# A change to a kernel

A Trainium2 kernel in Tile. Each change is traced through the code before it is run; then its result is given, and at the end why.

## The inputs

From the reference program:

~~~python
D_MODEL = 1024
BATCH = 1
SEQ = 256
DEPTH = 2
CTX_LEN = 256
GRID_W = 64
HEAD_DIM = 64
N_Q_HEADS = 4
N_KV_HEADS = 2
Q_PER_KV = N_Q_HEADS // N_KV_HEADS
Q_W = N_Q_HEADS * HEAD_DIM
KV_W = N_KV_HEADS * HEAD_DIM
FOURIER_GROUPS = 4
FOURIER_GROUP_W = 64
F_W = FOURIER_GROUPS * FOURIER_GROUP_W
N_BRANCH = 4
BRANCH_W = 256
IN_W = 3 * (Q_W + 2 * KV_W) + F_W + N_BRANCH * D_MODEL
Q_BLOCK = 128
WINDOW = 128
NA_KH_MAX = 8
NA_KW = 16
ROPE_THETA = 10000.0
N_EXPERTS = 16
EXPERT_FF = 1024
EC_CAPACITY = 2
N_MOD = 6
DN_ALPHA = (2 * DEPTH) ** 0.25
DN_BETA = (8 * DEPTH) ** -0.25
LN_EPS = 1e-6
RMS_EPS = 1e-6
NEG_INF = -1e30
kernel_name = "hybrid_gated_mixers_ec_moe_dit"
_drawn_inputs = setup_inputs
def setup_inputs(seed: int = 0) -> dict:
    key = jax.random.key(seed)
    ks = jax.random.split(key, 22)
    L, D, E, F = DEPTH, D_MODEL, N_EXPERTS, EXPERT_FF
    def nrm(k, shape, s):
        return jax.random.normal(k, shape, jnp.float32) * s
    return {
        "x": nrm(ks[0], (BATCH, SEQ, D), 1.0),
        "c": nrm(ks[1], (BATCH, D), 1.0),
        "ctx": nrm(ks[2], (BATCH, CTX_LEN, D), 1.0),
        "c_ctx": nrm(ks[3], (D,), 1.0),
        "w_mod": nrm(ks[4], (L, D, N_MOD * D), 0.5 * D ** -0.5),
        "b_mod": nrm(ks[5], (L, N_MOD * D), 0.02),
        "w_in": nrm(ks[6], (L, D, IN_W), D ** -0.5),
        "qk_gain": 1.0 + nrm(ks[7], (L, 2, HEAD_DIM), 0.1),
        "sink_logit": nrm(ks[8], (L, N_Q_HEADS), 0.5),
        "na_rpb": nrm(ks[9], (L, N_Q_HEADS, 2 * NA_KH_MAX - 1, 2 * NA_KW - 1), 0.5),
        "w_branch": nrm(ks[10], (L, N_BRANCH, BRANCH_W, D), DN_BETA * BRANCH_W ** -0.5),
        "w_out": nrm(ks[11], (L, D, D), DN_BETA * D ** -0.5),
        "ln1_g": 1.0 + nrm(ks[12], (L, D), 0.1),
        "ln1_b": nrm(ks[13], (L, D), 0.02),
        "w_router": nrm(ks[14], (L, D, E), D ** -0.5),
        "w_gate": nrm(ks[15], (L, E, D, F), D ** -0.5),
        "w_up": nrm(ks[16], (L, E, D, F), D ** -0.5),
        "w_down": nrm(ks[17], (L, E, F, D), DN_BETA * F ** -0.5),
        "ln2_g": 1.0 + nrm(ks[18], (L, D), 0.1),
        "ln2_b": nrm(ks[19], (L, D), 0.02),
    }
def setup_inputs(seed=0):
    import zlib
    import numpy as np
    out = dict(_drawn_inputs(seed))
    spreads = {}
    factors = {'ctx': 8.0,
     'c_ctx': 4.642,
     'b_mod': 8.0,
     'qk_gain': 8.0,
     'sink_logit': 171.72,
     'na_rpb': 8.0}
    for name, (base, spread) in spreads.items():
        noise = np.random.default_rng([zlib.crc32(name.encode()), seed]).standard_normal(out[name].shape)
        drawn = base * np.exp(spread * noise) if base else spread * noise
        out[name] = __import__('jax').numpy.asarray(drawn.astype(out[name].dtype))
    for name, factor in factors.items():
        out[name] = (out[name] * factor).astype(out[name].dtype)
    return out
~~~

## The kernel

This version passes the check below. Parts that the changes do not touch are left out, as marked.

~~~python
import math
from collections import deque
from contextlib import ExitStack, contextmanager
import concourse.bass as bass
import concourse.tile as tile
from concourse import mybir
from concourse._compat import with_exitstack
F32 = mybir.dt.float32
F32R = mybir.dt.float32r
AF = mybir.ActivationFunctionType
OP = mybir.AluOpType
AX = mybir.AxisListType.X
PSUM = bass.MemoryType.PSUM
D = 1024
S = 256
L = 2
NE = 16
CAP = 32
FF = 1024
NA = 2 * 8 - 1
NB = 2 * 16 - 1
ALPHA = (2 * L) ** 0.25
EPS = 1e-6
GATE0 = 1792
MIX = {"a": (0, 512), "f": (512, 256), "c": (768, 512), "d": (1280, 512)}
BR = {"a": 0, "f": 1, "c": 2, "d": 3}
CONST_COLS = {}
# ... lines 28 to 32 left out
N_CONST = _o
# ... lines 34 to 75 left out
def trunk(ctx: ExitStack, tc: tile.TileContext, x, c, ctx_in, c_ctx, w_mod, b_mod, w_in, qk_gain,
# ... lines 77 to 79 left out
    V, A, G, T = nc.vector, nc.scalar, nc.gpsimd, nc.tensor
    ctx.enter_context(tc.manual_schedule(engines={mybir.EngineType.SP, mybir.EngineType.Pool}))
    one = ctx.enter_context(tc.tile_pool(name="one", bufs=1))
    pool = ctx.enter_context(tc.tile_pool(name="pool", bufs=1))
    psum = ctx.enter_context(tc.tile_pool(name="psum", bufs=1, space=PSUM))
    N_RAW, N_W8, N_T2 = 4, 7, 7
    N4 = {"b4": 10, "p": 2, "pt": 2}
    def raw_t(shape):
        return pool.tile(shape, F32, name="raw", tag="raw", bufs=N_RAW)
    def w8(shape, dt=F32):
        return pool.tile(shape, dt, name="w8", tag="w8", bufs=N_W8)
    def b4(shape, tag="b4", dt=F32):
        return pool.tile(shape, dt, name=tag, tag=tag, bufs=N4[tag])
    def big(shape, tag, dt=F32):
        return pool.tile(shape, dt, name=tag, tag=tag, bufs=1)
    def t2(shape, dt=F32):
        return pool.tile(shape, dt, name="t2", tag="t2", bufs=N_T2)
    def st(shape, dt=F32):
        return pool.tile(shape, dt, name="st", tag="st", bufs=11)
    def ps_mm(shape=(128, 512)):
        return psum.tile(list(shape), F32, name="mm", tag="mm", bufs=4)
    def ps_t(shape=(128, 512)):
        return psum.tile(list(shape), F32, name="pt", tag="pt", bufs=2)
    def ps_s():
        return psum.tile([128, 2, 512], F32, name="ps", tag="ps", bufs=1)
    def bcast_row(ap, n):
        return bass.AP(tensor=ap.tensor, offset=ap.offset, ap=[[0, 128], [1, n]])
    idsel = one.tile([128, 144], F32, name="idsel")
# ... lines 108 to 112 left out
    cst = one.tile([128, N_CONST], F32, name="cst")
    def const(n):
        a, b = CONST_COLS[n]
        return cst[:, a:b]
# ... lines 117 to 120 left out
    ones = one.tile([128, 128], F32, name="ones")
    V.memset(ones, 1.0)
    neg_half = one.tile([128, 8], F32, name="nhalf")
    V.memset(neg_half, -0.5)
    c_st = one.tile([128, 8, 38], F32, name="c_st")
    V.memset(c_st, 0.0)
    bT, modT, lnT = [], [], []
    for l in range(L):
        bT.append(one.tile([128, 48], F32, name=f"bT{l}"))
        modT.append(one.tile([128, 12, 4, 2], F32, name=f"modT{l}"))
        lnT.append(one.tile([128, 4, 8], F32, name=f"lnT{l}"))
    affp = one.tile([128, 2, 2, NE], F32, name="affp")
    def load_bias(l):
        bsrc = t2([48, 128])
        G.dma_start(bsrc, b_mod[l].rearrange("(k p) -> k p", p=128))
        p = ps_t([128, 48])
        T.transpose(p, bsrc, ident[0:48, 0:48])
        V.tensor_copy(bT[l], p)
        lsrc = t2([32, 128])
        for n, v in enumerate((ln1_g, ln1_b, ln2_g, ln2_b)):
            G.dma_start(lsrc[8 * n:8 * n + 8], v[l].rearrange("(k p) -> k p", p=128))
        p = ps_t([128, 32])
        T.transpose(p, lsrc, ident[0:32, 0:32])
        V.tensor_copy(lnT[l].rearrange("p n k -> p (n k)"), p)
    def silu_c():
        e = t2([16, 128])
        A.activation(e, csrc, AF.Exp, scale=-1.0)
        V.tensor_scalar(e, e, 1.0, None, op0=OP.add)
        V.reciprocal(e, e)
        V.tensor_mul(e, e, csrc)
        p = ps_t([128, 2, 8])
        T.transpose(p.rearrange("p j k -> p (j k)"), e, ident[0:16, 0:16])
        V.tensor_copy(c_st[:, :, 6:8].rearrange("p k j -> p j k"), p)
    RAW = {}
    def mod_raw(l, ch):
        out_ = []
        for hf in range(2):
            def go(t, hf=hf):
                nc.sync.dma_start(t, w_mod[l, hf * 512:hf * 512 + 512, ch * 512:ch * 512 + 512]
                                  .rearrange("(k p) n -> p k n", p=128))
            out_.append((("mod", l, ch, hf), [128, 4, 512], go))
        return out_
# ... lines 163 to 177 left out
    def mod_acc(l, ch):
        q, grp = ch % 4, ch // 4
        if (l, "acc") not in mrows:
            mrows[l, "acc"] = ps_mm()
        p = mrows[l, "acc"]
        for r in range(2):
            for g in range(4):
                kt = 4 * r + g
                T.matmul(p[g * 32:g * 32 + 32, :], c_st[:, kt, 6 - 2 * q:38 - 2 * q], RAW["mod", l, ch, r][:, g, :],
                         start=q == 0 and r == 0, stop=q == 3 and r == 1)
    def mod_fin(l, grp):
        mrows[l, grp] = t2([128, 512])
        A.activation(mrows[l, grp], mrows[l, "acc"], AF.Copy)
        mod_tr(l, grp)
    def mod_tr(l, grp):
        p = ps_t([128, 4, 8])
        for g in range(4):
            T.matmul(p[:, g], mrows[l, grp][:, g * 128:g * 128 + 128], sel[:, 0:8], start=True, stop=True)
        mt = modT[l][:, 4 * grp:4 * grp + 4]
        V.tensor_tensor(mt, p.rearrange("p g (q j) -> p q g j", j=2),
                        bT[l][:, grp * 16:grp * 16 + 16].rearrange("p (q g) -> p q g", g=4).unsqueeze(3)
                        .to_broadcast([128, 4, 4, 2]), op=OP.add)
        for ch in (2, 3, 8, 9):
            if ch // 4 == grp:
                V.tensor_scalar(modT[l][:, ch], modT[l][:, ch], 1.0, None, op0=OP.add)
    AB = {}
    def affine(l, half):
        ab = one.tile([128, 2, 8, 2], F32, name=f"ab{l}{half}")
        sh, sc_ = (modT[l][:, 2 * m:2 * m + 2].rearrange("p c g j -> p (c g) j") for m in (3 * half, 3 * half + 1))
        if l == 0 and half == 0:
            V.tensor_copy(ab[:, 0], sc_)
            V.tensor_copy(ab[:, 1], sh)
        else:
            g_, b_ = (lnT[l][:, 0], lnT[l][:, 1]) if half else (lnT[l - 1][:, 2], lnT[l - 1][:, 3])
            V.tensor_tensor(ab[:, 0], sc_, g_.unsqueeze(2).to_broadcast([128, 8, 2]), op=OP.mult)
            V.tensor_tensor(ab[:, 1], sc_, b_.unsqueeze(2).to_broadcast([128, 8, 2]), op=OP.mult)
            V.tensor_tensor(ab[:, 1], ab[:, 1], sh, op=OP.add)
        AB[l, half] = ab
    def mod_a(l, half, kt, j):
        return AB[l, half][:, 0, kt, j:j + 1]
    def mod_b(l, half, kt, j):
        return AB[l, half][:, 1, kt, j:j + 1]
    gbc = {}
    def g_bcast(l, m, j):
        t = b4([128, D])
        gbc[l, m, j] = t
        for n in range(2):
            p = ps_mm()
            for g in range(4):
                T.matmul(p[:, g * 128:g * 128 + 128],
                         modT[l][:, 2 * m + n, g, j:j + 1].to_broadcast([128, 128]), ident,
                         start=True, stop=True)
            A.activation(t[:, n * 512:n * 512 + 512], p, AF.Copy)
    def in_raw(l, m):
# ... lines 232 to 234 left out
            def go(t):
                nc.sync.dma_start(t, w_in[l, :, c0:c0 + n].rearrange("(k p) n -> p k n", p=128))
            return [(("in", l, m, 0), [128, 8, 256], go)]
        for hf in range(2):
            def go(t, hf=hf):
                nc.sync.dma_start(t, w_in[l, hf * 512:hf * 512 + 512, c0:c0 + n]
                                  .rearrange("(k p) n -> p k n", p=128))
            res.append((("in", l, m, hf), [128, 4, 512], go))
        return res
    def gate_raw(l, i, dp):
        c0 = GATE0 + i * D + dp * 256
        def go(t):
            nc.sync.dma_start(t, w_in[l, :, c0:c0 + 256].rearrange("(k p) n -> p k n", p=128))
        return (("gate", l, i, dp), [128, 8, 256], go)
    def wb_raw(l, i):
        def go(t):
            nc.sync.dma_start(t, w_branch[l, i].rearrange("(k p) n -> p k n", p=128))
        return (("wb", l, i), [128, 2, D], go)
    def wo_raw(l, n, hf):
        def go(t):
            nc.sync.dma_start(t, w_out[l, hf * 512:hf * 512 + 512, n * 512:n * 512 + 512]
                              .rearrange("(k p) n -> p k n", p=128))
        return (("wo", l, n, hf), [128, 4, 512], go)
    def ex_raw(l, e, kind, q):
        w = {"g": w_gate, "u": w_up, "d": w_down}[kind]
        rows = w[l, e, q * 256:q * 256 + 256, :].rearrange("(k p) n -> p k n", p=128)
        def go(t):
            if isinstance(t, list):
                for k in range(2):
                    nc.sync.dma_start(t[k], rows[:, k])
            else:
                nc.sync.dma_start(t, rows)
        return (("ex", l, e, kind, q), [128, 2, D], go)
    def ex_w(l, e, kind, k):
        t = RAW["ex", l, e, kind, k // 2]
        return t[k % 2] if isinstance(t, list) else t[:, k % 2]
    def load_h():
        st_["h"] = []
        for t in range(4):
            h = b4([128, D], "pt" if t % 2 else "p")
            src = x[0] if t < 2 else ctx_in[0]
            nc.sync.dma_start(h, src[(t % 2) * 128:(t % 2) * 128 + 128, :])
            st_["h"].append(h)
    events = []
    def ev(fn, raws=(), lead=None):
        events.append((fn, list(raws)))
    split_done = {}
    tail = {}
    @contextmanager
    def inorder(*engines):
        with ExitStack() as es:
            for e in engines:
                if e in tail:
                    es.enter_context(tc.issue_after(tail[e]))
            start = len(nc.cur_bb.bb.instructions)
            yield
        for i in nc.cur_bb.bb.instructions[start:]:
            if i.engine in engines:
                tail[i.engine] = i
    def split(key, src, alloc):
        shape = list(src.shape)
        hi, lo = alloc(shape), alloc(shape)
        with inorder(mybir.EngineType.Activation):
            A.activation(hi, src, AF.Copy)
        V.tensor_tensor(lo, src, hi.bitcast(F32), op=OP.subtract)
        split_done[key] = (hi, lo)
    def ws(shape):
        return b4(shape, dt=F32R)
    def wbs(shape, dt=F32R):
        return pool.tile(shape, dt, name="wbs", tag="wbs", bufs=4)
    st_ = {}
    flags = set()
    def main(fn, *args):
        with inorder(mybir.EngineType.PE):
            return fn(*args)
    def small_loads(l):
        gq = pool.tile([128, 2, 64], F32, name="gq", tag="gq")
        G.dma_start(gq, bass.AP(tensor=qk_gain.tensor, offset=qk_gain.offset + l * 128, ap=[[0, 128], [1, 128]]))
        snk = pool.tile([128, 2, 4], F32, name="snk", tag="snk")
        G.dma_start(snk[:, 0], bass.AP(tensor=sink_logit.tensor, offset=sink_logit.offset + l * 4, ap=[[0, 128], [1, 4]]))
        V.tensor_scalar(snk[:, 1], snk[:, 0], 8.0, None, op0=OP.mult)
        wr = one.tile([128, 25, NE], F32, name="wr", tag="wr")
        end = 8 + 8 * (L - l)
        G.memset(wr[:, end:end + 1], 0.0)
        G.dma_start(wr[:, 0:8], w_router[l].rearrange("(k p) e -> p k e", p=128))
        st_["small"] = {"gq": gq, "snk": snk, "wr": wr}
    def layer(l):
        last = l == L - 1
        NT = 2 if last else 4
        NTOK = NT * 128
        hs = st_.get("h")
        loc = {}
        def ut_alloc():
            loc["uh"] = [w8([128, 4, 512], F32R) for _ in range(2)]
            loc["ul"] = [w8([128, 4, 512], F32R) for _ in range(2)]
# ... lines 330 to 342 left out
        def uh(kt, a, b):
            return loc["uh"][kt // 4][:, kt % 4, a:b]
        def ul(kt, a, b):
            return loc["ul"][kt // 4][:, kt % 4, a:b]
# ... lines 347 to 384 left out
        def post_alloc(m):
            qk[m] = (big([128, 4, 512], "q8", F32R), big([128, 3, 512], "k8", F32R))
            vv[m] = pool.tile([128, 4, 128], F32, name="v", tag="v", bufs=1)
        def rope(src, t, nh):
            b = t2([128, 6, 64])[:, 0:nh]
            cb = cos_t[:, t].unsqueeze(1).to_broadcast([128, nh, 64])
            s4 = src.rearrange("p h (f b d) -> p h f b d", f=2, b=2)
            b4_ = b.rearrange("p h (f b d) -> p h f b d", f=2, b=2)
            sn = sin_t[:, t].rearrange("p (f b d) -> p f b d", f=2, b=2)
            for blk in range(2):
                V.tensor_tensor(b4_[:, :, :, blk], s4[:, :, :, 1 - blk],
                                sn[:, :, blk].unsqueeze(1).to_broadcast([128, nh, 2, 16]), op=OP.mult)
            V.tensor_tensor(src, src, cb, op=OP.mult)
            V.tensor_tensor(src, src, b, op=OP.add)
# ... lines 399 to 453 left out
        def br_alloc(m):
            br[BR[m]] = w8([128, 2, 2, NTOK], F32R)
        def br_out(m, src, kv, ts):
            hi, lo = br[BR[m]][:, 0, kv, ts], br[BR[m]][:, 1, kv, ts]
            A.activation(hi, src, AF.Copy)
            V.tensor_tensor(lo, src, hi.bitcast(F32), op=OP.subtract)
        def scores(m, u):
            qT, kT = qk[m]
            s = ps_s()
            def qk_mm(dst, h, t, k0, k1):
                kv = h // 2
                r = slice(64 * kv, 64 * kv + 64)
                ts = slice(t * 128, t * 128 + 128)
                T.matmul(dst, qT[:, h, ts], kT[:, kv, k0:k1], start=True, stop=False)
                T.matmul(dst, qT[r, h, ts], kT[r, 2, k0:k1], start=False, stop=True)
            nm, rs = st([128, 8]), st([128, 8])
            P = b4([128, 2, 512], "p")
# ... lines 471 to 515 left out
        def p_tr(m, u):
            P = loc["P", m, u]
# ... lines 518 to 557 left out
        def units():
            us = [("lat", t, kv) for t in range(2) for kv in range(2)]
            if not last:
                us += [("ctx", t) for t in (2, 3)]
            return us
        def fourier_a(s):
            g = loc["g"]
            AS = b4([128, 2, 512])
            for ct in range(2):
                p = ps_t()
                for t in range(2):
                    T.matmul(p, g[:, 2 * s + t, ct * 128:ct * 128 + 128], cs_t[:, t], start=t == 0, stop=t == 1)
                (A.activation(AS[:, ct], p, AF.Copy) if ct else V.tensor_copy(AS[:, ct], p))
            loc["as", s] = AS
        def fourier_b(s):
            AS = loc["as", s]
            o = ps_t([128, 2, 256])
            for ct in range(2):
                T.matmul(o[:, ct], const("cc"), AS[:, ct, 0:256], start=True, stop=False)
                T.matmul(o[:, ct], const("sc"), AS[:, ct, 256:512], start=False, stop=True)
            br_out("f", o, slice(0, 2), slice(s * 256, s * 256 + 256))
        mg = {}
        def gate_mm(i, dt):
            hi, lo = split_done["gate", l, i, dt]
            p = ps_mm([128, NTOK])
            n = 0
            for kt in range(8):
                for ww, uu in ((hi, uh), (lo, uh), (hi, ul)):
                    T.matmul(p, ww[:, kt], uu(kt, 0, NTOK), start=n == 0, stop=n == 23)
                    n += 1
            loc["gp"] = p
        def prod_mm(i, dt):
            hi, lo = split_done["wb", l, i, dt // 2]
            o = (dt % 2) * 128
            p = ps_mm([128, NTOK])
            n = 0
            for k in range(2):
                for ww, j in ((hi, 0), (lo, 0), (hi, 1)):
                    T.matmul(p, ww[:, k, o:o + 128], br[i][:, j, k], start=n == 0, stop=n == 5)
                    n += 1
            return p
        def gate_post(i, dt, gp, pp):
            e = t2([128, NTOK])
            A.activation(e, gp, AF.Tanh, scale=0.5)
            q = 1024 // NTOK
            if i == ORDER[0]:
                if dt % q == 0:
                    mg[dt // q] = b4([128, q, NTOK])
                V.scalar_tensor_tensor(mg[dt // q][:, dt % q], e, 1.0, pp, op0=OP.add, op1=OP.mult)
            else:
                V.scalar_tensor_tensor(e, e, 1.0, pp, op0=OP.add, op1=OP.mult)
                m = mg[dt // q][:, dt % q]
                G.tensor_tensor(m, m, e, op=OP.add)
        def merged_split(hf):
            q = 1024 // NTOK
            if hf == 0 or not last:
                loc["m", hf] = w8([128, 8 if last else 4, NTOK], F32R), w8([128, 8 if last else 4, NTOK], F32R)
            for k in range(4):
                dt = 4 * hf + k
                hi, lo = merged(dt)
                src = mg[dt // q][:, dt % q]
                A.activation(hi, src, AF.Copy, scale=0.5)
                V.scalar_tensor_tensor(lo, src, 0.5, hi.bitcast(F32), op0=OP.mult, op1=OP.subtract)
            if hf:
                flags.add(("merged", l))
        def merged(dt):
            return [m[:, dt if last else dt % 4] for m in loc["m", 0 if last else dt // 4]]
        def ln_rows(key, g_, b_):
            t = (b4([128, D]), b4([128, D]))
            G.dma_start(t[0], bcast_row(g_, D))
            G.dma_start(t[1], bcast_row(b_, D))
            loc[key] = t
        def residual(dst, z, key):
            g_, b_ = loc[key]
            V.scalar_tensor_tensor(dst, z, ALPHA, g_, op0=OP.mult, op1=OP.mult)
            V.scalar_tensor_tensor(dst, b_, ALPHA, dst, op0=OP.mult, op1=OP.add)
        def y_mm(n, t):
            p = ps_mm()
            k = 0
            for kt in range(8):
                hi, lo = split_done["wo", l, n, kt // 4]
                mh, ml = merged(kt)
                ts = slice(t * 128, t * 128 + 128)
                for aa, bb in ((mh, hi), (mh, lo), (ml, hi)):
                    T.matmul(p, aa[:, ts], bb[:, kt % 4], start=k == 0, stop=k == 23)
                    k += 1
            return p
        def y_post(n, t, p):
            h = st_["h"][t]
            s = slice(n * 512, n * 512 + 512)
            tmp = wbs([128, 512], F32)
            V.tensor_tensor(tmp, p, gbc[l, 2, t // 2][:, s], op=OP.mult)
            if l == 0:
                V.scalar_tensor_tensor(h[:, s], h[:, s], ALPHA, tmp, op0=OP.mult, op1=OP.add)
            else:
                V.tensor_tensor(h[:, s], h[:, s], tmp, op=OP.add)
            if n == 0:
                loc["bn", t] = st([128, 2, 6])
            V.bn_stats(loc["bn", t][:, n], h[:, s])
        def ln_stats(bn):
            ag = st([128, 4])
            V.bn_aggr(ag[:, 0:2], bn)
            V.tensor_scalar(ag[:, 2:3], ag[:, 1:2], EPS, None, op0=OP.add)
            G.tensor_tensor(ag[:, 3:4], ag[:, 2:3], neg_half[:, 0:1], op=OP.pow)
            return ag[:, 0:1], ag[:, 3:4]
        def normalise(h, bn):
            mu, rstd = ln_stats(bn)
            V.tensor_scalar(h, h, mu, rstd, op0=OP.subtract, op1=OP.mult)
        NS = NT // 2
        def route_weights():
            wr, red = loc["wr"], t2([128, 2, NS, 2, NE])
            for s in range(NS):
                wa = wr[:, 8 + 8 * s:16 + 8 * s]
                sc_, sh = (AB[l, 1][:, i, :, s:s + 1].to_broadcast([128, 8, NE]) for i in range(2))
                V.tensor_tensor(wa, wr[:, 0:8], sc_, op=OP.mult)
                tmp = t2([128, 8, NE])
                V.tensor_tensor(tmp, wr[:, 0:8], sh, op=OP.mult)
                for i, w in enumerate((wa, tmp)):
                    V.tensor_reduce(red[:, 0, s, i], w.rearrange("p k e -> p e k"), axis=AX, op=OP.add)
            p = ps_t([128, NS, 2, NE])
            T.matmul(p, ones, red[:, 0], start=True, stop=True)
            A.activation(red[:, 1, :, 0], p[:, :, 0], AF.Copy, scale=-1.0)
            A.activation(red[:, 1, :, 1], p[:, :, 1], AF.Copy)
            loc["rc"] = red
        def route(t):
            h = st_["h"][t]
            s = t // 2
            mu, rstd = ln_stats(loc["bn", t])
            p = ps_mm([128, 128])
            u = b4([128, 8, 128])
            for hf in range(2):
                pt = ps_t([128, 4, 128])
                for k in range(4):
                    T.transpose(pt[:, k], h[:, (4 * hf + k) * 128:(4 * hf + k) * 128 + 128], ident)
                dst = u[:, 4 * hf:4 * hf + 4]
                (A.activation(dst, pt, AF.Copy) if hf else V.tensor_copy(dst, pt))
            V.tensor_scalar(h, h, mu, rstd, op0=OP.subtract, op1=OP.mult)
            for kt in range(8):
                g, w = kt % 4, 8 + 8 * s + kt
                T.matmul(p[g * 32:g * 32 + 32], loc["wr"][:, w:w + 2].rearrange("p k e -> p (k e)"), u[:, kt],
                         start=kt < 4, stop=kt >= 4)
            part = t2([128, 128])
            A.activation(part, p, AF.Copy)
            lg = ps_t([128, NE])
            T.matmul(lg, part, sel, start=True, stop=True)
            rc = loc["rc"][:, 1, s]
            sm, e, z = st([128, 4]), st([128, NE]), st([128, NE])
            V.scalar_tensor_tensor(z, rc[:, 0], mu, lg, op0=OP.mult, op1=OP.add)
            V.scalar_tensor_tensor(z, z, rstd, rc[:, 1], op0=OP.mult, op1=OP.add)
            V.tensor_reduce(sm[:, 0:1], z, axis=AX, op=OP.max, negate=True)
            A.activation(e, z, AF.Exp, bias=sm[:, 0:1], accum_out=sm[:, 1:2])
            V.reciprocal(sm[:, 2:3], sm[:, 1:2])
            V.tensor_scalar(affp[:, t % 2, s], e, sm[:, 2:3], None, op0=OP.mult)
        def choose_rows(s):
            p = ps_t([NE, 256])
            for t in range(2):
                T.transpose(p[:, t * 128:t * 128 + 128], affp[:, t, s], ident)
            cur = t2([NE, 256])
            V.tensor_copy(cur, p)
            loc["cur", s] = cur
        def choose_top(s):
            cur = loc["cur", s]
            m8 = st([NE, 8])
            for r in range(CAP // 8):
                V.max(m8, cur)
                V.match_replace(cur, m8, cur, -1.0)
            V.tensor_scalar(cur, cur, -1.0, None, op0=OP.is_equal)
        def choose_slots(s):
            cur = loc["cur", s]
            p = ps_t([128, 2, NE])
            for t in range(2):
                T.transpose(p[:, t], cur[:, t * 128:t * 128 + 128], ident[0:NE, 0:NE])
            mk = pool.tile([128, 2, NE], F32, name="mk", tag="mk", bufs=2)
            V.tensor_copy(mk, p)
            p = ps_t([128, 2, NE])
            T.matmul(p[:, 0], const("tri"), mk[:, 0], start=True, stop=True)
            T.matmul(p[:, 1], ones, mk[:, 0], start=True, stop=False)
# ... lines 735 to 737 left out
        W = 32 * NS
        def onehot(gr, s):
            if s == 0:
                loc["oh", gr] = t2([128, NS, 2, 4, 32])
            for t in range(2):
                V.tensor_tensor(loc["oh", gr][:, s, t],
                                loc["mk", s][:, t, 4 * gr:4 * gr + 4].unsqueeze(2).to_broadcast([128, 4, 32]),
                                const("iota").unsqueeze(1).to_broadcast([128, 4, 32]), op=OP.is_equal)
        def gather(gr, s, pr):
            if s == 0 and pr == 0:
                loc["xs", gr] = [b4([128, 4, 4, W]) for g in range(2)]
                loc["rows"] = big([128, NS, 2, 512], "q8")
            xs = loc["xs", gr]
            es = slice(2 * pr, 2 * pr + 2)
            aside = NS == 2 and gr == s == pr == 0
            pg = ps_mm() if gr == 0 and pr == 0 else ps_s()[:, 0]
            for t in range(2):
                for n in range(2):
                    T.matmul(pg[n * 64:n * 64 + 64], loc["oh", gr][:, s, t, es].rearrange("p e c -> p (e c)"),
                             st_["h"][2 * s + t][:, n * 512:n * 512 + 512], start=t == 0, stop=t == 1)
            rows = loc["rows"][:, s, pr]
            if aside:
                A.activation(rows, pg, AF.Copy)
            else:
                V.tensor_copy(rows[:, 0:256], pg[:, 0:256])
                A.activation(rows[:, 256:512], pg[:, 256:512], AF.Copy)
            p = (ps_mm if gr == 0 and pr == 0 else ps_t)([128, 4, 2, 2, 32])
            for q in range(4):
                T.transpose(p[:, q].rearrange("p n e c -> p (n e c)"), rows[:, q * 128:q * 128 + 128], ident)
            for n in range(2):
                for q in range(4):
                    kt = 4 * n + q
                    dst = xs[n][:, q, es, s * 32:s * 32 + 32]
                    if q % 2 or aside:
                        A.activation(dst, p[:, q, n], AF.Identity, scale=mod_a(l, 1, kt, s), bias=mod_b(l, 1, kt, s))
                    else:
                        V.tensor_scalar(dst, p[:, q, n], mod_a(l, 1, kt, s), mod_b(l, 1, kt, s),
                                        op0=OP.mult, op1=OP.add)
        def scat_mat(gr):
            ow = t2([128, NS, 2, 4, 32])
            for s in range(NS):
                for t in range(2):
                    G.tensor_tensor(ow[:, s, t], loc["oh", gr][:, s, t],
                                    affp[:, t, s, 4 * gr:4 * gr + 4].unsqueeze(2).to_broadcast([128, 4, 32]),
                                    op=OP.mult)
            p = ps_t([128, NS, 2, 128])
            for s in range(NS):
                for t in range(2):
                    T.transpose(p[:, s, t], ow[:, s, t].rearrange("p e c -> p (e c)"), ident)
            sm = wbs([128, NS, 2, 128], F32)
            A.activation(sm, p, AF.Copy)
            loc["sm", gr] = sm
            y = big([128, NS, D], "k8")
            loc["y", gr] = [y[:, s] for s in range(NS)]
        moe = {}
        def swiglu(n, pg, pu):
            a = t2([n, 512])
            A.activation(a, pg, AF.Tanh, scale=0.5)
            V.scalar_tensor_tensor(a, a, 1.0, pg, op0=OP.add, op1=OP.mult)
            V.scalar_tensor_tensor(a, a, 0.5, pu, op0=OP.mult, op1=OP.mult)
            return a
        def gu0(e):
            xs = loc["xs", e // 4]
            pg, pu = ps_mm(), ps_mm()
            for kt in range(8):
                for kind, p in (("g", pg), ("u", pu)):
                    w = ex_w(l, e, kind, kt)
                    for fh in range(2):
                        T.matmul(p[fh * 64:fh * 64 + 64], xs[kt // 4][:, kt % 4, e % 4],
                                 w[:, fh * 512:fh * 512 + 512], start=kt == 0, stop=kt == 7)
            return swiglu(128, pg, pu)
# ... lines 809 to 828 left out
        def gu1(e):
            xs = loc["xs", e // 4]
            p = ps_mm()
            for kt in range(8):
                for j, kind in enumerate(("g", "u")):
                    w = ex_w(l, e, kind, kt)
                    for fh in range(2):
                        r = j * 64 + fh * 32
                        T.matmul(p[r:r + 32], xs[kt // 4][:, kt % 4, e % 4],
                                 w[:, fh * 512:fh * 512 + 512], start=kt == 0, stop=kt == 7)
            return swiglu(64, p[0:64], p[64:128])
# ... lines 840 to 856 left out
        def scat(gr):
            for s in range(NS):
                for t in range(2):
                    p = ps_s()
                    for dh in range(2):
                        T.matmul(p[:, dh], loc["sm", gr][:, s, t], loc["y", gr][s][:, dh * 512:dh * 512 + 512],
                                 start=True, stop=True)
                    pv_ = p.rearrange("p a b -> p (a b)")
                    m = moe[2 * s + t]
                    V.tensor_tensor(m, m, pv_, op=OP.add)
        def moe_start(t):
            moe[t] = b4([128, D])
            residual(moe[t], st_["h"][t], "ln1")
# ... lines 870 to 884 left out
        ORDER = (1, 0, 2, 3)
        fill = deque()
        def f_(fn, raws=(), mark=None):
            fill.append((fn, list(raws), mark))
        marks = set()
        def run_fill(n):
            for _ in range(n):
                if fill:
                    fn, raws, mark = fill.popleft()
                    ev(fn, raws)
                    if mark:
                        marks.add(mark)
        def until(mark):
            while mark not in marks:
                run_fill(1)
        def post_fill(m):
            def go(k):
                if k == 0:
                    post_alloc(m)
                    post_norm(m, 0)
                if k:
                    post_vec(m, k - 1)
                    post_tr(m, k - 1)
                if k < 3:
                    post_norm(m, k + 1)
            for k in range(5):
                f_(lambda k=k: go(k))
# ... lines 912 to 915 left out
                def go(k=k):
                    if k == 0:
                        br_alloc(m)
                    if 1 <= k <= n:
                        p_tr(m, us[k - 1])
                    if k >= 2:
                        pv(m, us[k - 2])
                    if k < n:
                        scores(m, us[k])
                f_(go, mark=("br", BR[m]) if k == n + 1 else None)
        if l == 0:
            def start():
                silu_c()
                load_bias(0)
            ev(start)
            for ch in range(4):
                ev(lambda ch=ch: mod_acc(0, ch), mod_raw(0, ch))
                if ch == 2:
                    ev(lambda: None, [(("x",), None, lambda _: load_h())])
            ev(lambda: mod_fin(0, 0))
            ev(lambda: affine(0, 0))
        ev(ut_alloc)
        ahead = set()
        def load_now(r):
            ahead.add(r[0])
            ev(lambda: None, [r])
        if last:
            for r in in_raw(l, "a"):
                load_now(r)
            for ch in range(4, 8):
                ev(lambda ch=ch: mod_acc(l, ch), mod_raw(l, ch))
        for kt in range(8):
# ... lines 948 to 952 left out
        def base():
            ln_rows("ln0", ln2_g[l - 1], ln2_b[l - 1])
            for t in range(2):
                residual(st_["h"][t], st_["h"][t], "ln0")
        modq = deque([(1, ch) for ch in range(8, 12)] if last else [])
        if l == 0:
            for ch in range(4, 12):
                modq.append((0, ch))
            for ch in range(4):
                modq.append((1, ch))
        def filler(dt):
            run_fill(-(-len(fill) // (8 - dt)))
            if modq and (dt == 3 if last else dt % 2 == 0):
                ll, ch = modq.popleft()
                if (ll, ch) == (1, 0):
                    ev(lambda: load_bias(1))
                ev(lambda: mod_mm(ll, ch), mod_raw(ll, ch))
                if ch % 4 == 3:
                    ev(lambda: mod_tr(ll, ch // 4))
        def proj(m):
            rs = {r[0][3]: r for r in in_raw(l, m)}
            n = MIX[m][1]
            def sp(kp):
                key = ("in", l, m, 0 if m == "f" else kp // 2)
                k0 = 2 * kp if m == "f" else 2 * (kp % 2)
                need = [rs[key[3]]] if (kp == 0 or (m != "f" and kp == 2)) and key not in ahead else []
                ev(lambda: split(("in", l, m, kp), RAW[key][:, k0:k0 + 2], ws), need)
            sp(0)
            for kp in range(4):
                if kp < 3:
                    sp(kp + 1)
                ev(lambda kp=kp: main(proj_unit, m, kp))
            if m == "f":
                ev(br_alloc_f)
                for s in range(NS):
                    ev(lambda s=s: fourier_a(s))
                    ev(lambda s=s: fourier_b(s))
# ... lines 990 to 993 left out
        def br_alloc_f():
            br_alloc("f")
        pend = [None]
        def gate(i):
            until(("br", i))
            def sp(dt):
                dp, d2 = divmod(dt, 2)
                r = gate_raw(l, i, dp)
                if dt == 0 and ("wb", l, i) not in ahead:
                    ev(lambda: None, [wb_raw(l, i)])
                ev(lambda: split(("gate", l, i, dt), RAW[r[0]][:, :, d2 * 128:d2 * 128 + 128], ws),
                   [] if d2 else [r])
                if d2 == 0:
                    ev(lambda: split(("wb", l, i, dp), RAW["wb", l, i][:, :, dp * 256:dp * 256 + 256], wbs))
            sp(0)
            for dt in range(8):
                def unit(dt=dt):
                    main(gate_mm, i, dt)
                    pp = main(prod_mm, i, dt)
                    prev, pend[0] = pend[0], (i, dt, loc["gp"], pp)
                    if prev:
                        gate_post(*prev)
                if dt < 7:
                    sp(dt + 1)
                ev(unit)
                filler(dt)
            def flush():
                prev, pend[0] = pend[0], None
                gate_post(*prev)
            ev(flush)
        if last:
            ev(lambda: mod_fin(l, 1))
        proj("a")
        proj("f")
        gate(1)
        if last:
            ev(base)
        proj("c")
        gate(0)
        f_(bias_table)
        proj("d")
        gate(2)
        gate(3)
        while fill:
            run_fill(1)
        if l == 0:
            ev(load_h)
        def prep():
            for j in range(NS):
                g_bcast(l, 2, j)
            affine(l, 1)
            route_weights()
        ev(prep)
        ev(lambda: merged_split(0))
        def sp_wo(n, hf):
            r = wo_raw(l, n, hf)
            tiles = [lambda sh: w8(sh, F32R), lambda sh: big(sh, "wbr", F32R) if hf else w8(sh, F32R)]
            ev(lambda: split(r[0], RAW[r[0]], lambda sh: tiles.pop(0)(sh)), [r])
        for hf in range(2):
            sp_wo(0, hf)
        ev(lambda: merged_split(1))
        yp = [None]
        def y_done(n, t, p):
            y_post(n, t, p)
            if n == 1:
                route(t)
        for n in range(2):
            for t in range(NT):
                def unit(n=n, t=t):
                    p = main(y_mm, n, t)
                    prev, yp[0] = yp[0], (n, t, p)
                    if prev:
                        y_done(*prev)
                    if t == 3 and n == 1:
                        choose_rows(0)
                        choose_top(0)
                ev(unit)
                if n == 0 and t == NT - 1:
                    for hf in range(2):
                        sp_wo(1, hf)
        def y_last():
            y_done(*yp[0])
            choose_rows(NS - 1)
            choose_top(NS - 1)
            if NS == 2:
                choose_slots(0)
                onehot(0, 0)
                gather(0, 0, 0)
            choose_slots(NS - 1)
            onehot(0, NS - 1)
            gather(0, NS - 1, 0)
        ev(y_last)
        def moe_prep():
            for j in range(NS):
                g_bcast(l, 5, j)
            ln_rows("ln1", ln1_g[l], ln1_b[l])
            for t in range(NT):
                moe_start(t)
        gu, down = (gu1, down1) if last else (gu0, down0)
        for e in range(NE):
            gus = [ex_raw(l, e, k, q) for q in range(4) for k in ("g", "u")]
# ... lines 1095 to 1097 left out
            def s1(e=e, box=box):
                box["a"] = gu(e)
            ev(s1, gus)
            if e == 0:
                for s in range(NS):
                    ev(lambda s=s: gather(0, s, 1))
                ev(lambda: scat_mat(0))
                ev(moe_prep)
            if e == 2 and not last:
                ev(lambda: small_loads(l + 1))
            if e % 4 == 0 and e:
                ev(lambda gr=gr: scat(gr - 1))
            if 0 < e % 4 <= NS and e < 12:
                ev(lambda gr=gr, s=e % 4 - 1: onehot(gr + 1, s))
                for pr in range(2):
                    ev(lambda gr=gr, s=e % 4 - 1, pr=pr: gather(gr + 1, s, pr))
                if e % 4 == NS:
                    ev(lambda gr=gr: scat_mat(gr + 1))
            def s2(e=e, box=box):
                down(e, box["a"])
            ev(s2, ds)
        if last:
            ev(lambda: ln_rows("ln2", ln2_g[l], ln2_b[l]))
        ev(lambda: scat(3))
        for t in range(NT):
            ev(lambda t=t: moe_end(t))
        def finish():
            st_["h"] = [moe[t] for t in range(NT)]
            if not last:
                affine(l + 1, 0)
        ev(finish)
    for l in range(L):
        layer(l)
    LEAD = 16
    flat = [(j, r) for j, (fn, rs) in enumerate(events) for r in rs]
    ring = ["raw"] * N_RAW + ["wbr"] + ["w8"] * N_W8
    first = (["k8", "b4", "b4"], ["k8", "b4"])
    pos, used, n_ex = 0, 0, 0
    for j, (fn, rs) in enumerate(events):
        used += len(rs)
        while pos < min(len(flat), used + LEAD):
            key, shape, go = flat[pos][1]
            if shape is None:
                go(None)
            elif key[0] == "ex":
                lx = key[1]
                tag = first[lx][n_ex] if n_ex < len(first[lx]) else ring[(n_ex - len(first[lx])) % len(ring)]
                if ("merged", lx) not in flags or tag in ("w8", "wbr") and ("wo", lx, 1, 1) not in split_done:
                    break
                n_ex += 1
                RAW[key] = (raw_t(shape) if tag == "raw" else w8(shape) if tag == "w8"
                            else [b4([128, D]), b4([128, D])] if tag == "b4" else big(shape, tag))
                go(RAW[key])
            else:
                n_ex = 0
                RAW[key] = big(shape, "wbr") if key[0] == "wb" else raw_t(shape)
                go(RAW[key])
            pos += 1
        fn()
_INS = ['x', 'c', 'ctx', 'c_ctx', 'w_mod', 'b_mod', 'w_in', 'qk_gain', 'sink_logit', 'na_rpb', 'w_branch',
        'w_out', 'ln1_g', 'ln1_b', 'w_router', 'w_gate', 'w_up', 'w_down', 'ln2_g', 'ln2_b']
_OUTS = [((1, 256, 1024), 'float32')]
def kernel(**inputs):
# ... lines 1161 to 1168 left out
    for name, a in [(n, _np.ascontiguousarray(inputs[n])) for n in _INS] + [("consts", tables), ("eye", eye)]:
        arrays[f"in_{name}_dram"] = a
        args.append(nc.dram_tensor(f"in_{name}_dram", a.shape, _mybir.dt.from_np(a.dtype), kind="ExternalInput").ap())
    for i, (shape, dtype) in enumerate(_OUTS):
        dt = _mybir.dt.from_np(_np.dtype(dtype))
        args.append(nc.dram_tensor(f"out_{i}_dram", shape, dt, kind="ExternalOutput").ap())
    with _tile.TileContext(nc) as tc:
        trunk(tc, *args)
    r = _run(nc, [arrays], core_ids=[0])
    got = tuple(r.results[0][f"out_{i}_dram"] for i in range(len(_OUTS)))
    return got[0]
~~~

## The check

Each version is built for the chip and then run in the instruction-level simulator with its race detector on. The run must end, and the outputs must be finite and agree with the reference within bounds. A version can fail by a data race, a semaphore race, a deadlock, NaN or inf, wrong values, a read of memory that it has not written, or a refusal by the build. The simulator fills memory that was never written with NaN and refuses most reads of bytes that still belong to an earlier tile. Tile gives a tile its slot at its first write; tiles of one tag take their slots in the order in which the code first writes them, while other ready work may be reordered; a deadlock over slots is found when the kernel is built. The race detector takes semaphore waits and drains, with what follows from them, as order. Queue order serves between TensorE's matmuls and transposes, except in the row-tile case below; on another engine it does not order a compute instruction's write after an earlier compute instruction's read, whatever the distance. It also counts as data races, when nothing orders them, two engines on one PSUM bank and 32-partition quadrant, reads included; two matmuls from different row tiles of one tiling mode into one bank and quadrant; and two Pool instructions in which different Q7 cores both read or both write the same 16 partitions, the cores being counted from each operand's start partition. A wait on an engine's compute instruction covers its earlier compute instructions. Most reads of SBUF or PSUM bytes last written under another tensor's name are refused, padding included.

## Change 1, to the kernel above

~~~diff
--- before.py
+++ after.py
@@ -746,7 +746,6 @@
         def gather(gr, s, pr):
             if s == 0 and pr == 0:
                 loc["xs", gr] = [b4([128, 4, 4, W]) for g in range(2)]
-                loc["rows"] = big([128, NS, 2, 512], "q8")
             xs = loc["xs", gr]
             es = slice(2 * pr, 2 * pr + 2)
             aside = NS == 2 and gr == s == pr == 0
@@ -755,7 +754,7 @@
                 for n in range(2):
                     T.matmul(pg[n * 64:n * 64 + 64], loc["oh", gr][:, s, t, es].rearrange("p e c -> p (e c)"),
                              st_["h"][2 * s + t][:, n * 512:n * 512 + 512], start=t == 0, stop=t == 1)
-            rows = loc["rows"][:, s, pr]
+            rows = t2([128, 512])
             if aside:
                 A.activation(rows, pg, AF.Copy)
             else:
@@ -1130,8 +1129,8 @@
         layer(l)
     LEAD = 16
     flat = [(j, r) for j, (fn, rs) in enumerate(events) for r in rs]
-    ring = ["raw"] * N_RAW + ["wbr"] + ["w8"] * N_W8
-    first = (["k8", "b4", "b4"], ["k8", "b4"])
+    ring = ["raw"] * N_RAW + ["wbr", "q8"] + ["w8"] * N_W8
+    first = (["k8","b4","b4"], ["k8","b4","b4","b4","b4"])
     pos, used, n_ex = 0, 0, 0
     for j, (fn, rs) in enumerate(events):
         used += len(rs)
~~~

### Trace

1. The diff by hunk.
   - `gather`, first hunk: removes the `loc["rows"]` tile `[128, NS, 2, 512]` of tag `q8`.
   - `gather`, second hunk: each call now takes `rows = t2([128, 512])`, tag `t2`, 7 slots.
   - `ring` gains `"q8"` after `"wbr"`, so expert weights `[128, 2, D]` can sit in tag `q8`, 1 slot.
   - `first` for layer 1 grows from `["k8","b4"]` to `["k8","b4","b4","b4","b4"]`. The layer 0 list is the same. Tag `b4` has 10 slots.

2. Size of the `t2` tile. 512 F32 is 2048 bytes. `onehot` already takes `t2([128, NS, 2, 4, 32])`, which is 512 F32 at NS = 2, so the tag does not grow. The slice `rows[:, q * 128:q * 128 + 128]` stays inside 512. Both halves, or all of it under `aside`, are written before `T.transpose` reads them. This closes.

3. Does `t2` run short? At `gather(0, 0, 0)` in layer 0, the tiles that may be live are `loc["cur", 1]`, `loc["oh", 0]`, the `red` tile until the last `route`, and `rows`. That is 4 of 7. Each `rows` is released by its four transposes, which need only a PSUM slot. No wait loops back.

4. Tag `q8` for weights. `post_alloc` uses `[128, 4, 512]` F32R, 8192 bytes, and the weight is 2 x 1024 x 4 = 8192 bytes. In layer 0 `q8` comes after the three `first` entries, four `raw` and one `wbr`. The earlier `qk` tile is done before `("merged", lx)` is set. A later `post_alloc` in layer 1 waits only for expert matmuls of layer 0. `go` treats it as a plain tile, since only `b4` gives a list. This closes by the slot release.

5. Tag `b4` in layer 1: what does one entry take? `RAW[key] = ([b4([128, D]), b4([128, D])] if tag == "b4"`, so each entry takes two slots. Four entries take 8 of 10, where the earlier list took 2.

6. When are they first written? The loop breaks on an expert key while `("merged", lx) not in flags`. That flag is set by `merged_split(1)`. The extra term about `split_done` applies only to `tag in ("w8", "wbr")`, so `k8` and `b4` pass. At the first `unit(n=0, t=0)`, `used` has counted both `wo(0, *)` keys, so `used + LEAD` reaches 16 further: `wo(1,0)`, `wo(1,1)`, then 14 expert keys. Keys 0 to 4 take `k8` and four `b4` entries, then `raw` entries follow. All 8 `b4` tiles are therefore traced before any `y` unit, and `nc.sync.dma_start` is their first write.

7. Who else holds `b4` then? `finish` of layer 0 sets `st_["h"] = [moe[t] ...]`, and `moe_start` made each with `moe[t] = b4([128, D])`. `moe_end` is partly left out; the printed `finish` still hands on those tiles. In layer 1 `base` does `residual(st_["h"][t], st_["h"][t], "ln0")` in place, and `load_h` is called only under `l == 0`. So `h[0]` and `h[1]` stay in two `b4` slots through `y_post`, `route`, `gather` and `moe_start`. `g_bcast(1, 2, 0)` holds one more until the last `y_post`. The `mg` tiles go after `merged_split(1)`, and the `ln0` rows after `base`.

8. Count: 2 (`h`) + 1 (`gbc`) + 8 (weights) = 11. Does the eleventh resolve? The last weight tile can wait for `gbc`, whose final reader `y_post(1, 1)` needs only `wbs` and `st`, so it may be scheduled ahead. After that `h` 2 + weights 8 = 10, all full.

9. The next `b4` first write in code order is `u = b4([128, 8, 128])` in `route(0)`, written by `V.tensor_copy(dst, pt)`. Which slot can come free?
   - Weight tiles are read by `gu1`, `T.matmul(p[r:r + 32], xs[kt // 4]..., w...)`, for experts 0 on. That needs `xs`, two further `b4` tiles from `gather(0, 0, 0)`.
   - `gather` needs `loc["oh", 0]`, then `mk`, then `affp`, which `route` writes from logits made out of `u`.
   - `h` is read in `gather` and in `moe_start`, both after `route`.
   So `u` waits for the weights or `h`, and both wait for `u`.

10. Could `u` go first? Tiles of a tag get their slots in the code's order of first writes, and the weights come earlier in that order. With the old list the sum was 2 + 1 + 2 = 5, plus `u` and then `xs`, which fits 10.

11. Layer 0, for comparison: `h` sits in tags `p` and `pt`, `gbc` takes 2, and weights 4. That leaves room for `u`, and the hunk does not touch it.

12. Weighing. The `t2` and `q8` moves close. The layer 1 `b4` list fills all ten slots with tiles whose readers depend on an eleventh. This holds for any schedule and is met while slots are allotted, before any simulation. The forecast is a slot deadlock found by the build.

Verdict before the run: it deadlocks (chance of passing: 4 in 100).

### Result

The version deadlocked.

~~~text
DeadlockException: Deadlock detected!
Tile b4_9113 (needed by I-9125, InstActivation from kernel.py::693) is waiting for a slot of tag 'b4' (without tag= or offset=, a tile's tag is its name) of pool 'pool' (bufs=10); all of that tag's slots are held by b4_4275, b4_4278, b4_8948, b4_8949, b4_8952, b4_8953, b4_8956, b4_8957, b4_8960, b4_8961.
Tile raw_9247 (needed by I-9248, InstDMACopy from kernel.py::266) is waiting for a slot of tag 'raw' (without tag= or offset=, a tile's tag is its name) of pool 'pool' (bufs=4); all of that tag's slots are held by raw_8964, raw_8966, raw_8968, raw_8970.
If the tiles on a line above must be live at the same time, raise bufs= for their tag or give some of them another tag.
  line 1174, in kernel: with _tile.TileContext(nc) as tc:
~~~

## Trying a fix

Steps 5 to 10 found this. `b4_9113` is `u` of `route`, the eight names from `b4_8948` to `b4_8961` are the four weight pairs, and `b4_4275` and `b4_4278` are the two `h` tiles. The `raw_9247` line follows from `gu1` never starting. One pair must go, leaving two slots for `u` and then `xs`.

~~~diff
--- before.py
+++ after.py
@@ -1131,5 +1131,5 @@
     flat = [(j, r) for j, (fn, rs) in enumerate(events) for r in rs]
     ring = ["raw"] * N_RAW + ["wbr", "q8"] + ["w8"] * N_W8
-    first = (["k8","b4","b4"], ["k8","b4","b4","b4","b4"])
+    first = (["k8","b4","b4"], ["k8","b4","b4","b4"])
     pos, used, n_ex = 0, 0, 0
     for j, (fn, rs) in enumerate(events):
~~~

Three pairs give 2 `h` + 6 weights = 8. One `gbc` and one `u` fill ten; once those are done, the two `xs` tiles fill ten again, which lets `gu1(0)` run and free six before `moe_prep` takes five. The fit has no spare slot. The remaining risks are a left-out holder of `b4`, and the `q8` and `t2` moves, which the first deadlock kept from being simulated. Both look sound, so a pass is likely. Chance of passing: 85 in 100.

The patched version passed the check.

The pass confirms that three pairs leave room for `u` and `xs`; the patched version was not run on a chip. The patch cures the fault for the check and gives up one early pair: that key now takes the first tag of `ring`, a `raw` slot, and each later expert key of layer 1 moves on by one place in `ring`. The `t2` and `q8` moves passed together, so neither is proven alone. That the two older holders are `h` rests on the left-out `moe_end`, so it is likely. No other place needs mending.

## Why change 1 failed

The rule that decides the case is stated with the check: tiles of one tag are first written in the order in which the code writes them. The weights are traced before `route`, so `u` cannot overtake them. Before the change, layer 1 took one `b4` pair, and the spare slots let `u` and then `xs` in, so `gu1(0)` could free the weights.

On a chip. The build stops while the instructions are being ordered, so no program exists and nothing reaches a chip.

The trace in hindsight. Steps 5 to 10 decided it. The message also bears out that `gbc` had left, as step 8 argued.

Step 8 has one false detail: `y_post(1, 1)` "needs only `wbs` and `st`". It allocates no `st` tile, since that happens under `if n == 0`, and it also reads the PSUM tile `p`. The conclusion stands.

Step 9 names `V.tensor_copy(dst, pt)`, which is first in code order; the instruction reported is the activation that writes the other half of `u`.

Step 3 tests `t2` only at `gather(0, 0, 0)`. The failing build settled nothing about `t2` or `q8`; the patched version keeps both moves and passed. Step 7 calls `moe_end` "partly left out", but none of its definition is printed, only its call.

To carry over. When a prefetch list takes more slots of a shared tag, count tiles rather than entries, add the long-lived holders, and check that the tiles the prefetched data's first reader depends on still find a slot, layer by layer.
